# A change to a kernel

A Trainium2 kernel in raw Bass. Each change is traced through the code before it is run; then its result is given, and at the end why.

## The inputs

From the reference program:

~~~python
D_MODEL = 1024
BATCH = 1
SEQ = 1024
DEPTH = 2
N_EVEN = (DEPTH + 1) // 2
N_ODD = DEPTH // 2
DN_ALPHA = (2.0 * DEPTH) ** 0.25
DN_BETA = (8.0 * DEPTH) ** -0.25
RNN_WIDTH = D_MODEL // 2
RNN_HEADS = 8
RNN_HEAD_DIM = RNN_WIDTH // RNN_HEADS
CONV_WIDTH = 4
RG_C = 8.0
MLA_HEADS = 8
MLA_NOPE = 64
MLA_ROPE = 32
MLA_V = 64
MLA_Q_RANK = D_MODEL // 4
MLA_KV_RANK = D_MODEL // 8
MLA_WIDTH = MLA_HEADS * MLA_V
ROPE_THETA = 10000.0
Q_BLOCK = 128
AB_WIDTH = RNN_WIDTH + MLA_WIDTH
AB_IN = RNN_WIDTH + AB_WIDTH + MLA_Q_RANK + MLA_KV_RANK + MLA_ROPE
SSD_INNER = 2 * D_MODEL
SSD_HEAD_DIM = 64
SSD_HEADS = SSD_INNER // SSD_HEAD_DIM
SSD_GROUPS = 4
SSD_STATE = 128
SSD_CHUNK = 128
SSD_CONV_DIM = SSD_INNER + 2 * SSD_GROUPS * SSD_STATE
SSD_IN = SSD_INNER + SSD_CONV_DIM + SSD_HEADS
DEPTH_2 = 1
MIX_WIDTH = D_MODEL
ATTN_WIDTH = MIX_WIDTH // 2
SSM_WIDTH = MIX_WIDTH - ATTN_WIDTH
HEAD_DIM = 64
N_HEADS = ATTN_WIDTH // HEAD_DIM
BLOCK = 128
SSM_GROUP = 16
D_FF = 2816
def setup_inputs(seed=0):
    out = dict(first_inputs(seed))
    for name, value in second_inputs(seed + 1).items():
        if name != "x":
            out[name + "_2"] = value
    return out
def setup_inputs(seed=0):
    import zlib
    import numpy as np
    out = dict(_drawn_inputs(seed))
    spreads = {}
    factors = {'ab_conv_b': 2.693,
     'ab_gate_a_b': 8.0,
     'ab_gate_x_b': 8.0,
     'mla_q_norm': 8.0,
     'mla_kv_norm': 8.0,
     'ssd_conv_b': 4.148,
     'a_re_2': 200.0,
     'b_glu_2': 23.167,
     'ffn2_post_g_2': 3.542,
     'a_im_2': 33.296,
     'log_dt_2': 37.944,
     'b_re_2': 45.32,
     'b_im_2': 46.936,
     'c_re_2': 45.472,
     'c_im_2': 46.256}
    for name, (base, spread) in spreads.items():
        noise = np.random.default_rng([zlib.crc32(name.encode()), seed]).standard_normal(out[name].shape)
        drawn = base * np.exp(spread * noise) if base else spread * noise
        out[name] = __import__('jax').numpy.asarray(drawn.astype(out[name].dtype))
    for name, factor in factors.items():
        out[name] = (out[name] * factor).astype(out[name].dtype)
    return out
~~~

## The kernel

This version passes the check below. Parts that the changes do not touch are left out, as marked.

~~~python
import math
from contextlib import ExitStack
import numpy as np
import concourse.bass as bass
from concourse import mybir
F32 = mybir.dt.float32
F32R = mybir.dt.float32r
I32 = mybir.dt.int32
ALU = mybir.AluOpType
ACT = mybir.ActivationFunctionType
P = 128
SEQ = 1024
D = 1024
KT = D // P
TT = SEQ // P
HALF = 512
RNN = 512
MLA_HEADS, NOPE, ROPE = 8, 64, 32
# ... lines 19 to 21 left out
DN_ALPHA = 4.0 ** 0.25
# ... lines 23 to 35 left out
B_IN = 0
# ... lines 37 to 73 left out
class Steps:
    def __init__(self, eng, sem):
        self.eng, self.sem, self.n, self.i, self.per = eng, sem, 0, None, 0
    def __call__(self, ins):
        self.n += 1
        ins.then_inc(self.sem, 1)
        return self.n
    def wait(self, mark=None):
        k = self.n if mark is None else mark
        self.eng.wait_ge(self.sem, k if self.i is None else k + self.i * self.per)
    def link(self, ins):
        self(ins)
        self.wait()
# ... lines 87 to 95 left out
def _build(nc, ctx, ins, out):
# ... lines 97 to 105 left out
    WH = at("WH", 8, [P, 2, 1024], F32R)
    WL = at("WL", 16, [P, 2, 1024], F32R)
    IDENT = at("IDENT", 24, [P, P])
# ... lines 109 to 114 left out
    EP = at("EP", 29.65625, [P, 24])
    EDX = at("EDX", 29.75, [P, TT, SSD_HEADS])
    CDEC = at("CDEC", 30.75, [P, TT, SSD_HEADS])
    ACC = at("ACC", 32, [P, KT, SEQ])
    XH = at("XH", 64, [P, KT, SEQ], F32R)
    XL = at("XL", 96, [P, KT, SEQ], F32R)
# ... lines 121 to 126 left out
    XIN = at("XIN", 128, [P, TT, D])
# ... lines 128 to 133 left out
    POSI = at("POSI", 200, [P, SEQ], I32)
# ... lines 135 to 225 left out
    PS = [ctx.enter_context(nc.psum_tensor(f"PS{k}", [P, 1024], F32)) for k in range(2)]
    PA = ctx.enter_context(nc.psum_tensor("PA", [P, 1024], F32))
    PB = ctx.enter_context(nc.psum_tensor("PB", [P, 1024], F32))
# ... lines 229 to 236 left out
    W_LO = [sem(f"w_lo{s}") for s in range(2)]
    BLOCK_DONE = [sem(f"block_done{s}") for s in range(2)]
# ... lines 239 to 242 left out
    def load_block(sp, b, src, cols=1024, i=None, per=0, kt=KT, view=None):
        s, n = b % 2, times(b, i, per)
        if i is not None or n > 1:
            sp.wait_ge(W_LO[s], n - 1)
        for dst, part in (view(WS[:, s]) if view else [(WS[:, s, 0:cols].rearrange("p (k c) -> p k c", k=kt), src)]):
            sp.dma_start(dst, part).then_inc(W_LOADED[s], 16)
    def split_hi(act, b, i=None, per=0, cols=1024):
        if b >= B_END:
            return
        s, n = b % 2, times(b, i, per)
        act.wait_ge(W_LOADED[s], load_count(b, i, per))
        if i is not None or n > 1:
            act.wait_ge(BLOCK_DONE[s], n - 1)
        nc.scalar.activation(WH[:, s, 0:cols], WS[:, s, 0:cols], ACT.Copy).then_inc(W_HI[s], 1)
    def split_lo(dve, b, i=None, per=0, cols=1024):
        if b >= B_END:
            return
        s, n = b % 2, times(b, i, per)
        dve.wait_ge(W_HI[s], n)
        nc.vector.tensor_tensor(WL[:, s, 0:cols], WS[:, s, 0:cols], WH[:, s, 0:cols].bitcast(F32),
                                ALU.subtract).then_inc(W_LO[s], 1)
    LO_H, HI_H = slice(0, HALF), slice(HALF, SEQ)
    KR_BLOCK = B_IN + 15
# ... lines 266 to 271 left out
    def half(h):
        return slice(0, SEQ) if h is None else slice(h * HALF, (h + 1) * HALF)
    def block_products(pe, b, hi, lo, kt=KT, i=None, per=0, after=None, width=P, h=None, ks=None):
        s, n = b % 2, times(b, i, per)
        ks = range(kt) if ks is None else ks
        if ks[0] == 0:
            pe.wait_ge(W_LO[s], n)
            if i is not None or n > 1:
                pe.wait_ge(PS_READ[s], n - 1)
        for k in ks:
            if after:
                after(k)
            terms = [(WH, hi), (WH, lo), (WL, hi)]
            for j, (w, x) in enumerate(terms):
                for c in ([half(0), half(1)] if h is None else [half(h)]):
                    last = nc.tensor.matmul(PS[s][0:width, c], w[:, s, k * width:(k + 1) * width], x[:, k, c],
                                            start=(k == 0 and j == 0), stop=(k == kt - 1 and j == 2))
        if ks[-1] == kt - 1:
            last.then_inc(BLOCK_DONE[s], 1)
# ... lines 291 to 298 left out
    def norm_squares(act, name, x, wait=None, i=None, bufs=T):
        turn, sq0, kts = NORM[name]
        d_sq = 0 if i is None else i * kts
        for k in range(kts):
            if wait:
                wait(k)
# ... lines 305 to 307 left out
    def norm_rstd(act, steps, name, n, eps, i=None, bufs=T):
        turn, sq0, kts = NORM[name]
        act.wait_ge(SUMMED, sq0 + kts + (0 if i is None else i * kts))
        steps.link(nc.scalar.activation(bufs[0][:], PA[:], ACT.Ln, bias=EP[:, eps:eps + 1], scale=1.0 / n))
        nc.scalar.activation(bufs[1][:], bufs[0][:], ACT.Exp, scale=-0.5).then_inc(RSTD, 1)
    def norm_rows(pe, name, i=None, bufs=T):
        turn, sq0, kts = NORM[name]
        d_sq = 0 if i is None else i * kts
        for k in range(kts):
            pe.wait_ge(SQ, sq0 + k + 1 + d_sq)
            for h in range(2):
                last = nc.tensor.matmul(PA[:, h * HALF:(h + 1) * HALF], ONES[:], bufs[k % 2][:, h * HALF:(h + 1) * HALF],
                                        start=(k == 0), stop=(k == kts - 1))
            last.then_inc(SUMMED, 1)
    X_OK = sem("x_parts")
    AX_STORED, AX_LOADED = sem("scaled_x_stored"), sem("scaled_x_loaded")
    CONST, VECS = sem("constants"), sem("vectors_loaded")
    EPS6, EPS5 = 0, 1
    def const_pool(pool, st):
        ms = nc.gpsimd.memset
        for tile in (IDENT, CMASK):
            st(ms(tile[:], 0.0))
        st(ms(ONES[:], 1.0))
        st(ms(SM[:], 0.0))
        st(ms(EP[:, 0:1], 1e-6))
        st(ms(EP[:, 1:2], 1e-5))
        st(ms(EP[:, 2:3], 0.5))
        st.wait()
        sel = nc.gpsimd.affine_select
        st(sel(out=IDENT[:], in_=IDENT[:], compare_op=ALU.not_equal, fill=1.0, base=0, pattern=[[-1, P]], channel_multiplier=1))
# ... lines 338 to 343 stand in the diff
                c = NOPE + 16 * half + k
# ... lines 345 to 351 stand in the diff
        for name, src in (("conv_b", "ab_conv_b"), ("ga_b", "ab_gate_a_b"), ("gx_b", "ab_gate_x_b"), ("lam", "ab_lambda"),
                          ("qn", "mla_q_norm"), ("kvn", "mla_kv_norm"), ("ln1_g", "ab_ln_g"), ("ln1_b", "ab_ln_b"),
                          ("ln2_g", "ssd_ln_g"), ("ln2_b", "ssd_ln_b"), ("f1_pre", "ffn1_pre_g_2"),
                          ("f1_post", "ffn1_post_g_2"), ("m_pre", "mix_pre_g_2"), ("m_post", "mix_post_g_2"),
                          ("f2_pre", "ffn2_pre_g_2"), ("f2_post", "ffn2_post_g_2"), ("dsk", "d_skip_2"), ("bglu", "b_glu_2")):
            yield vec(name, 0, VEC[name][1]), rows(ins[src][0])
        for g in range(SSD_GROUPS):
            for c0, n, ch in ((0, 4, g * GW), (4, 1, SSD_INNER + g * P), (5, 1, SSD_INNER + SSD_GROUPS * P + g * P)):
                yield (vec("ssd", 34 * g + 4 * c0, 4 * n).rearrange("p (t k) -> p t k", k=4),
                       ins["ssd_conv_w"][0][:, ch:ch + n * P].rearrange("k (t p) -> p t k", p=P))
                yield vec("ssd", 34 * g + 24 + c0, n), rows(ins["ssd_conv_b"][0][ch:ch + n * P])
# ... lines 363 to 372 stand in the diff
    VECS1 = sem("first_vectors_loaded")
    N_VECS1 = 16 * 9
    N_VECS = 16 * (len(list(vec_parts())) - 8)
    XLD = [sem(f"x_tile_loaded{s}") for s in range(TT)]
    XTURNED, XHI, XCOP = sem("x_tile_turned"), sem("x_tile_hi"), sem("x_tile_copied")
    PAB = (PA, PB)
# ... lines 379 to 406 stand in the diff
    C3 = float(np.float32(2 * math.pi - C1 - C2))
    PI_LOW = 3.1415925
    def wrap(st, r, k, x, turns):
        v = nc.vector
        st.link(v.tensor_scalar(k, x, INV2PI, turns, ALU.mult, ALU.add))
        st.link(v.tensor_scalar(k, k, MAGIC, None, ALU.add))
# ... lines 413 to 433 left out
    RR = slice(NOPE, NOPE + ROPE)
    RS_ = slice(NOPE + ROPE, P)
    w_ab = ins["ab_w_in"][0].rearrange("(k p) c -> p k c", p=P)
    def in1_cols(j):
        return j * P if j < 4 else (RNN + 1024 + (j - 4) * P if j < 7 else RNN + (j - 7) * P)
    def kr_view(ws):
        w = ws.rearrange("p (k c) -> p k c", k=KT)
        c0 = AB_IN - ROPE
        for r in range(4):
            for half in range(2):
                src = c0 + 16 * (half if r % 2 == 0 else 1 - half)
                yield w[:, :, 32 * r + 16 * half:32 * r + 16 * half + 16], w_ab[:, :, src:src + 16]
# ... lines 446 to 456 stand in the diff
        v = nc.vector
        lam = vec("lam", 0, 4)
        if part == 0:
            dve.wait_ge(ROPE_F, 1)
            st.link(v.tensor_copy(SM[:, 300:302], PB[:, 0:2]))
            st.link(v.tensor_copy(COS[RR], POSI[RR]))
            st.link(v.tensor_scalar(T[2][RR], COS[RR], SM[RR, 300:301], None, ALU.mult))
            wrap(st, SIN[RR], PB[RR], T[2][RR], 0.0)
        elif part == 1:
            wrap(st, COS[RR], PB[RR], T[2][RR], 0.25)
# ... lines 467 to 478 left out
    def rope_scalar(act, part):
# ... lines 480 to 483 left out
        else:
            act.wait_ge(SMALL_V, LAM_ABS)
            nc.scalar.activation(SM[:, 272:276], SM[:, 260:264], ACT.Exp, scale=-1.0).then_inc(SMALL_A, 1)
    def conv(st, dst, b, taps, bias, last_sem):
        v, src = nc.vector, PS[b % 2]
        st.link(v.tensor_scalar(dst, src[:], taps(3), bias, ALU.mult, ALU.add))
        for d in range(1, 4):
            i_ = v.scalar_tensor_tensor(dst[:, d:], src[:, :SEQ - d], taps(3 - d), dst[:, d:], ALU.mult, ALU.add)
            if d < 3:
                st.link(i_)
# ... lines 494 to 502 stand in the diff
                rg_tensor(pe, RG_AT[j])
            if j == 9:
                pe.wait_ge(RG_SCALAR, rg_gated(1))
                norm_rows(pe, "q", bufs=LB)
            if j == 11:
                pe.wait_ge(RSTD, 1)
                norm_rows(pe, "kv", bufs=LB)
    def in1_scalar(act, st):
        for j in range(16):
            b = B_IN + j
            if 7 <= j < 15:
                if j == 13:
                    act.wait_ge(QN, 3)
                act.wait_ge(BLOCK_DONE[b % 2], times(b))
                nc.scalar.activation(G[:, j - 7], PS[b % 2][:], ACT.Silu).then_inc(PS_READ[b % 2], 1)
            if j == 15:
                rg_roots(act, 2)
                act.wait_ge(BLOCK_DONE[b % 2], times(b))
                act.wait_ge(SMALL_V, ROPE_R)
                nc.scalar.activation(T[2][RR], PS[b % 2][RS_], ACT.Copy).then_inc(SMALL_A, 1)
            split_hi(act, b + 2)
# ... lines 524 to 541 left out
    def in1_vector(dve, st):
        dve.wait_ge(VECS1, N_VECS1)
        for j in range(16):
            b = B_IN + j
            if j < 7:
                dve.wait_ge(BLOCK_DONE[b % 2], times(b))
            if j < 4:
                conv(st, Y[:, j], b, lambda k: vec("conv_w", 4 * j + k), vec("conv_b", j), PS_READ[b % 2])
            elif j < 7:
                nc.vector.tensor_copy(Y[:, j], PS[b % 2][:]).then_inc(PS_READ[b % 2], 1)
            elif j == 15:
                rg_scan(dve, st, 2)
                dve.wait_ge(BLOCK_DONE[b % 2], times(b))
                st(nc.vector.tensor_tensor(Y[RR, 7], PS[b % 2][RR], COS[RR], ALU.mult))
# ... lines 556 to 558 left out
            split_lo(dve, b + 2)
# ... lines 560 to 572 left out
    BDZ, BDL = sem("gate_weights_zeroed"), sem("gate_weights_loaded")
    RGP, RG_SCALAR, RG_VECTOR = (sem(n) for n in ("rg_products", "rg_by_scalar", "rg_by_vector"))
    def rg_gated(t):
        return 10 * (t // 2) + 2 * (t % 2) + 2
    def rg_decayed(t):
        return 10 * (t // 2) + 4 + 2 * (t % 2) + 2
# ... lines 579 to 585 stand in the diff
    def rg_loads(sp):
        sp.wait_ge(BDZ, 1)
        for k, name in enumerate(("ab_gate_a_w", "ab_gate_x_w")):
            w = ins[name][0].rearrange("(t r) i j -> r i t j", r=2)
            for r in range(2):
                sp.dma_start(BD[64 * r:64 * r + 64, k, :, 64 * r:64 * r + 64], w[r]).then_inc(BDL, 16)
    def rg_tensor(pe, t):
        if t == 0:
            pe.wait_ge(BDL, 64)
            pe.wait_ge(SMALL_V, ROPE_R)
            pe.wait_ge(PS_READ[(B_IN + 3) % 2], times(B_IN + 3))
            pe.wait_ge(PS_READ[(B_IN + 2) % 2], times(B_IN + 2))
# ... lines 598 to 601 left out
        for k in range(2):
            for h in range(2):
                last = nc.tensor.matmul(PAB[k][:, h * HALF:(h + 1) * HALF], BD[:, k, t], Y[:, t, h * HALF:(h + 1) * HALF],
                                        start=True, stop=True)
            last.then_inc(RGP, 1)
    def rg_gates(act, t):
        if t == 2:
            act.wait_ge(RG_VECTOR, 4)
        for k, (dst, b) in enumerate(((RGR, "ga_b"), (RGI, "gx_b"))):
            act.wait_ge(RGP, 2 * t + k + 1)
            nc.scalar.activation(dst[:, t % 2], PAB[k][:], ACT.Sigmoid, bias=vec(b, t)).then_inc(RG_SCALAR, 1)
    def rg_decay(act, t):
# ... lines 614 to 617 left out
        nc.scalar.activation(RGAA[:, t % 2], RGR[:, t % 2], ACT.Exp, scale=c).then_inc(RG_SCALAR, 1)
        act.wait_ge(RG_SCALAR, rg_decayed(t) - 1)
        nc.scalar.activation(RGR[:, t % 2], RGR[:, t % 2], ACT.Tanh, scale=c).then_inc(RG_SCALAR, 1)
    def rg_roots(act, t0):
        for t in (t0, t0 + 1):
            act.wait_ge(RG_VECTOR, 4 * (t // 2) + t % 2 + 1)
            nc.scalar.activation(RGR[:, t % 2], RGR[:, t % 2], ACT.Sqrt, scale=-1.0).then_inc(RG_SCALAR, 1)
# ... lines 625 to 630 left out
    def rg_scan(dve, st, t0):
        v = nc.vector
        for t in (t0, t0 + 1):
# ... lines 634 to 636 left out
    class Attention:
# ... lines 638 to 643 left out
        def score_cols(self, qb):
            a = HALF if qb in (1, 3) else 0
            return slice(a, a + (qb + 1) * P)
        def scores(self, pe, v):
# ... lines 648 to 654 left out
            for c in range(0, qb + 1, 4):
                m = min(4, qb + 1 - c)
                for s in range(2):
                    last = nc.tensor.matmul(PS[s][:, a + c * P:a + (c + m) * P], self.queries(p, s)[:, qb * P:(qb + 1) * P],
                                            self.keys(p, s)[:, c * P:(c + m) * P], start=True, stop=True)
            last.then_inc(SCORED, 1)
        def turn(self, pe, v, s, c):
# ... lines 662 to 666 left out
            for kb in range(4 * c, min(4 * c + 4, qb + 1)):
                last = nc.tensor.transpose(PA[:, s * HALF + (kb - 4 * c) * P:s * HALF + (kb - 4 * c + 1) * P],
                                           PP[:, s, kb * P:(kb + 1) * P], IDENT[:])
            last.then_inc(TURNED[s], 1)
        def weigh(self, pe, v):
# ... lines 672 to 676 left out
            for kb in range(qb + 1):
                for s in range(2):
                    last = nc.tensor.matmul(PB[HD * s:HD * s + HD, HALF + (qb % 4) * P:HALF + (qb % 4 + 1) * P], self.values(p, s, kb),
                                            PT[u % 2][:, s, kb * P:(kb + 1) * P], start=(kb == 0), stop=(kb == qb))
            last.then_inc(WEIGHTED, 1)
        def norm_turn(self, pe, p):
# ... lines 683 to 687 left out
            nc.tensor.transpose(PB[0:16, 0:P], SUMS[:, 16 * (g % 2):16 * (g % 2) + 16], IDENT[:]).then_inc(NORM_T, 1)
# ... lines 689 to 730 left out
        def copy_out(self, eng, v, s, c):
            u, qb = self.u0 + v, v % TT
            eng.wait_ge(TURNED[s], self.chunks(u) + c + 1)
            if u >= 2:
                eng.wait_ge(WEIGHTED, u - 1)
# ... lines 736 to 758 left out
        def vector(self, dve, st, v0, v1):
            tv = nc.vector
            for v in range(v0, v1 + 2):
                if v < v1:
# ... lines 763 to 765 left out
                    for s in range(2):
# ... lines 767 to 772 left out
                        tv.tensor_scalar(SM[:, 8 + k:9 + k], SM[:, k:k + 1], -self.scale, None, ALU.mult).then_inc(NEG_MAX, 1)
# ... lines 774 to 797 left out
        def norm_vector(self, dve, p, part):
            g = self.g0 + p
            if part == 0:
                dve.wait_ge(NORM_T, g + 1)
                nc.vector.tensor_copy(ROWS[:], PB[0:16, 0:P]).then_inc(NORM_C, 1)
# ... lines 803 to 826 left out
    mla.scale = MLA_SCALE
    w_uq = ins["mla_w_uq"][0].rearrange("(k p) c -> p k c", p=P)
    w_ukv = ins["mla_w_ukv"][0]
    def q_norm_vector(dve, st):
        dve.wait_ge(VECS, N_VECS)
# ... lines 832 to 839 left out
    def mla_loads(sp, st):
# ... lines 841 to 852 left out
        sp.dma_start(ACC[:], XRES.rearrange("k p t -> p k t")).then_inc(AX_LOADED, 16)
    def head_weights(sp, i, s):
# ... lines 855 to 858 left out
        sp.dma_start(WK[:, s], w_ukv[:, bass.ds(2 * P * i + P * s, NOPE)]).then_inc(WQL[s], 16)
# ... lines 860 to 869 left out
        bank, order = chunk_bank(i, c), chunk_order(i)
# ... lines 871 to 891 left out
    def project_scalar(act, i, c):
        bank, h, t = chunk_bank(i, c), half(c % 2), (i + 1) % 2
        act.wait_ge(QKP, 6 * i + chunk_order(i).index(c) + 1)
        if c < 4:
            nc.scalar.activation(QT[t][0:NOPE, c // 2, h], bank[0:NOPE], ACT.Copy)
            nc.scalar.activation(RTMP[RR, c // 2, h], bank[RS_], ACT.Copy).then_inc(QKC, 1)
        else:
            nc.scalar.activation(KTT[t][0:NOPE, 0, h], bank[0:NOPE], ACT.Copy)
            nc.scalar.activation(KTT[t][0:NOPE, 1, h], bank[NOPE:P], ACT.Copy).then_inc(QKC, 1)
# ... lines 901 to 904 left out
        bank, h, t, s = chunk_bank(i, c), half(c % 2), (i + 1) % 2, c // 2
# ... lines 906 to 950 left out
    def mla_scalar(act):
# ... lines 952 to 954 left out
        for t in range(TT):
            act.wait_ge(VPROD, t + 1)
            nc.scalar.activation(VTOK[:, t], PA[:, half(t % 2)], ACT.Copy).then_inc(VCOP, 1)
# ... lines 958 to 974 left out
    def gate1_vector(dve, st):
        for k in range(KT):
# ... lines 977 to 980 left out
            if k >= 2:
                dve.wait_ge(X_OK, TT + k - 1)
# ... lines 983 to 990 left out
    def gate1_lo(dve, k):
        dve.wait_ge(XHI, TT + k + 1)
        nc.vector.tensor_tensor(HL[:, k], T[k % 2][:], HH[:, k].bitcast(F32), ALU.subtract).then_inc(X_OK, 1)
    def gate1_scalar(act):
        for k in range(KT):
            act.wait_ge(GHI, k + 1)
            nc.scalar.activation(HH[:, k], T[k % 2][:], ACT.Copy).then_inc(XHI, 1)
# ... lines 998 to 1001 left out
    def out1_tensor(pe):
        for m in range(KT):
            block_products(pe, B_OUT + m, HH, HL, after=(lambda k: pe.wait_ge(X_OK, TT + k + 1)) if m == 0 else None)
    def acc_vector(dve, st, b0, turn):
        for m in range(KT):
            b = b0 + m
            dve.wait_ge(BLOCK_DONE[b % 2], times(b))
            nc.vector.tensor_tensor(ACC[:, m], ACC[:, m], PS[b % 2][:], ALU.add).then_inc(PS_READ[b % 2], 1)
# ... lines 1010 to 1026 left out
    def ln_vector(dve, st, turn, name, g, split):
        v = nc.vector
        for h in range(2):
            c = half(h)
            dve.wait_ge(MROW, 2 * turn + h + 1)
            for k in range(KT):
                v.scalar_tensor_tensor(ACC[:, k, c], PB[:, c], -1.0 / D, ACC[:, k, c], ALU.mult, ALU.add).then_inc(LN_VECTOR, 1)
        for h in range(2):
            c = half(h)
            dve.wait_ge(RSTD, NORM[name][0] + h + 1)
            for k in range(KT + 2):
                if k < KT:
                    v.scalar_tensor_tensor(ACC[:, k, c], ACC[:, k, c], vec(g, k), T[1][:, c], ALU.mult, ALU.mult).then_inc(LN_VECTOR, 1)
                if k >= 2 and split:
                    dve.wait_ge(LNB, 2 * KT * h + 2 * k - 2)
                    v.tensor_tensor(XL[:, k - 2, c], ACC[:, k - 2, c], XH[:, k - 2, c].bitcast(F32), ALU.subtract).then_inc(X_OK, 1)
                elif k >= 2 and h == 0:
                    pre_low(dve, 0, 0, k - 2)
        if split:
            for k in range(KT):
                if k == 0:
                    dve.wait_ge(X_OK, 4 * KT)
                st(v.tensor_scalar(ACC[:, k], ACC[:, k], DN_ALPHA, None, ALU.mult))
    def ln_tensor(pe, turn, name):
        sq0 = NORM[name][1]
        pe.wait_ge(LN_VECTOR, LN_TURN * turn + MSUM + 1)
        for h in range(2):
            nc.tensor.matmul(PB[:, half(h)], ONES[:], T[2][:, half(h)], start=True, stop=True).then_inc(MROW, 1)
        for h in range(2):
            for k in range(KT):
                pe.wait_ge(SQ, sq0 + KT * h + k + 1)
                nc.tensor.matmul(PA[:, half(h)], ONES[:], SQB[:, k, half(h)], start=(k == 0), stop=(k == KT - 1)).then_inc(SUMMED, 1)
    def ln_square(act, turn, h, k):
        act.wait_ge(LN_VECTOR, LN_TURN * turn + CEN + KT * h + k + 1)
        nc.scalar.activation(SQB[:, k, half(h)], ACC[:, k, half(h)], ACT.Square).then_inc(SQ, 1)
    def ln_rstd(act, st, name, h):
# ... lines 1063 to 1065 left out
        nc.scalar.activation(T[1][:, c], T[0][:, c], ACT.Exp, scale=-0.5).then_inc(RSTD, 1)
    def ln_bias(act, turn, b, h, k, done):
        act.wait_ge(LN_VECTOR, LN_TURN * turn + LNS + KT * h + k + 1)
        nc.scalar.activation(ACC[:, k, half(h)], ACC[:, k, half(h)], ACT.Identity, bias=vec(b, k)).then_inc(done, 1)
    def ln_scalar(act, st, turn, name, b, split):
# ... lines 1071 to 1076 left out
        for h in range(2):
            if h == 1 and not split:
                pre_rstd(act, st, 0, 0)
            for k in range(KT):
# ... lines 1081 to 1083 left out
                if split:
                    act.wait_ge(LNB, 2 * KT * h + 2 * k + 1)
                    nc.scalar.activation(XH[:, k, half(h)], ACC[:, k, half(h)], ACT.Copy).then_inc(LNB, 1)
# ... lines 1087 to 1094 left out
    def row_products(pe, b, k, h, width, last):
# ... lines 1096 to 1099 left out
        if last:
            i_.then_inc(BLOCK_DONE[s], 1)
    def dt_tensor(pe, part):
        if part == 0:
            first = SSD_AT[0, "in", 0]
            for b in (B_DT, first):
                pe.wait_ge(W_LO[b % 2], times(b))
                pe.wait_ge(PS_READ[b % 2], times(b) - 1)
            for h in range(2):
                late = KT // 2 * h
                for k in range(KT + late):
                    if k < KT:
                        pe.wait_ge(X_OK, 2 * KT + KT * h + k + 1)
# ... lines 1113 to 1130 left out
    def dt_vector(dve, st, part):
# ... lines 1132 to 1134 left out
        if part == 0:
            dve.wait_ge(BLOCK_DONE[B_DT % 2], times(B_DT))
            v.tensor_copy(DTR[0:SSD_HEADS], PS[B_DT % 2][0:SSD_HEADS]).then_inc(PS_READ[B_DT % 2], 1)
# ... lines 1138 to 1145 left out
        elif part == 2:
# ... lines 1147 to 1151 left out
            st.wait()
            v.scalar_tensor_tensor(ADT[:], DTT[:], -1.0, vec("alog", 0, 32).unsqueeze(1).broadcast_to([P, TT, SSD_HEADS]),
                                   ALU.mult, ALU.mult).then_inc(SMALL_V, 1)
        else:
# ... lines 1156 to 1158 left out
            v.tensor_copy(EP[:, 3:4], EP[:, 0:1]).then_inc(SMALL_V, 1)
    def dt_scalar(act, part):
        if part == 0:
            split_hi(act, B_DT + 2, cols=cols_of(B_DT + 2))
        elif part == 1:
            act.wait_ge(SMALL_V, DTX)
            nc.scalar.activation(DTE_[:], DTE_[:], ACT.Exp, scale=-1.0).then_inc(SMALL_A, 1)
            a = vec("alog", 0, 32)
            nc.scalar.activation(a, a, ACT.Exp).then_inc(SMALL_A, 1)
        else:
# ... lines 1169 to 1171 left out
            nc.scalar.activation(CSROW[:].rearrange("p a l -> p (a l)"), PB[:, HALF:HALF + 2 * P], ACT.Copy).then_inc(SMALL_A, 1)
# ... lines 1173 to 1294 left out
    def ssd_scan_tensor(pe, g):
        pe.wait_ge(SCOPY, 5 * g + 5)
        pe.wait_ge(SSILU, 6 * g + 6)
        for c in range(TT):
            n = TT * g + c
            tok = slice(c * P, (c + 1) * P)
            if c:
                pe.wait_ge(SMR, n)
            nc.tensor.matmul(PB[:, 0:P], BT[:, tok], CT[:, tok], start=True, stop=True).then_inc(SCB, 1)
            if c:
                pe.wait_ge(SPREV, 7 * g + c)
                nc.tensor.matmul(PA[:, 0:GW], CT[:, tok], PREV[:], start=True, stop=True).then_inc(SYO, 1)
            if c < TT - 1:
                pe.wait_ge(SXDD, 7 * g + c + 1)
                nc.tensor.matmul(PA[:, HALF:HALF + GW], BTOK[:, c], XDD[c % 2][:], start=True, stop=True).then_inc(SST, 1)
# ... lines 1310 to 1317 left out
    def ssd_scalar(act, st):
# ... lines 1319 to 1324 left out
        for g in range(SSD_GROUPS):
# ... lines 1326 to 1335 left out
            for c in range(TT):
                if c < TT - 1:
                    ssd_decay(act, g, c + 1)
                if c % 2 == 0:
                    b = SSD_AT[g, "z", c // 2]
                    act.wait_ge(BLOCK_DONE[b % 2], times(b))
# ... lines 1342 to 1565 left out
        nc.scalar.activation(r, r, ACT.Exp, scale=-0.5).then_inc(Q_RSTD, 1)
# ... lines 1567 to 1679 left out
    QUADS = 2 * FFN_QUADS
# ... lines 1681 to 1743 left out
        last = (b0 + 4 * FFN_HEAD - 2, b0 + 4 * FFN_HEAD - 1)
# ... lines 1745 to 1768 left out
    def quads_pool(pool, turn, b0):
# ... lines 1770 to 1773 left out
        n0 = 7 * (QUADS * turn + QUADS - 1)
# ... lines 1775 to 1961 left out
    def ffn_hidden(dve, turn, b, f, h, last):
# ... lines 1963 to 1966 left out
        dve.wait_ge(BLOCK_DONE[g], times(b))
        v.tensor_tensor(T[0][:, d], PS[g][:, c], RPRE[:, c], ALU.mult).then_inc(PS_READ[g], 1)
        if not last:
            split_lo(dve, b + 2)
        dve.wait_ge(BLOCK_DONE[u], times(b + 1))
        if n >= 2:
            dve.wait_ge(HEAD_STORED[f % 2], 64 * turn + 16 * (n // 2))
        v.tensor_tensor(T[1][:, d], PS[u][:, c], RPRE[:, c], ALU.mult).then_inc(PS_READ[u], 1)
# ... lines 1975 to 1979 left out
    def quads_vector(dve, st, turn, n, b0):
# ... lines 1981 to 1996 left out
        def scaled(m, h, by):
            x = rows[:, 2 * m + h]
            return tt(x, x, by, ALU.mult)
# ... lines 2000 to 2027 left out
        st.wait()
# ... lines 2029 to 2033 left out
        if s == 1:
            st.wait()
# ... lines 2036 to 2038 left out
        last = scaled(1, 0, r[0] if s == 0 else U3S[:])
        last.then_inc(GATE_OK, 1) if s == 0 else st(last)
        lo(A22)
        if not more:
            st.wait()
# ... lines 2044 to 2048 left out
        st.wait()
        scaled(0, 1, r[1] if s == 0 else U2S[:]).then_inc(GATE_OK if s == 0 else HID_OK, 1)
# ... lines 2051 to 2056 left out
    def ffn_vector(dve, st, turn, b0):
# ... lines 2058 to 2081 left out
        for part in range(2):
            for m in range(KT):
                b = out_block(b0, part, m)
                dve.wait_ge(BLOCK_DONE[b % 2], times(b))
                ps = PS[b % 2][:]
                (v.tensor_copy(ACC[:, m], ps) if part == 0 else v.tensor_tensor(ACC[:, m], ACC[:, m], ps, ALU.add)).then_inc(PS_READ[b % 2], 1)
# ... lines 2088 to 2135 left out
    def mix_scalar(act, st):
# ... lines 2137 to 2143 left out
        for j in range(16):
# ... lines 2145 to 2147 left out
            if 9 <= j < 13:
                act.wait_ge(MVT, j - 8)
                nc.scalar.activation(MV[:, :, (j - 9) * P:(j - 8) * P], PAB[(j - 9) % 2][:].rearrange("p (t c) -> p t c", t=TT),
                                     ACT.Copy).then_inc(MVC, 1)
            if j == 6:
                act.wait_ge(S5_PRODUCTS, S5CT + 1)
                for r in range(2):
                    src = PA[0:64].rearrange("p (k q r c) -> p k q r c", k=2, q=S5_Q, r=2)[:, :, :, r]
                    nc.scalar.activation(CC[64 * r:64 * r + 64], src, ACT.Copy).then_inc(S5_COPIES, 1)
            if j == 15:
                act.wait_ge(SMALL_V, MULT1)
                nc.scalar.activation(LOGC[:], PA[:], ACT.Ln).then_inc(SMALL_A, 1)
# ... lines 2160 to 2163 left out
    def mix_vector(dve, st):
        tt = nc.vector.tensor_tensor
        for h in range(2):
            dve.wait_ge(Q_RSTD, 2 + h + 1)
            for j in range(MIX_HEAD):
                b, c = mix_block(j, h), half(h)
                dve.wait_ge(BLOCK_DONE[b % 2], times(b))
                tt(mix_dst(j)[:, c], PS[b % 2][:, c], RPRE[:, c], ALU.mult).then_inc(PS_READ[b % 2], 1)
# ... lines 2172 to 2174 left out
        for j in range(16):
            b = mix_block(j)
            if j >= MIX_HEAD:
                dve.wait_ge(BLOCK_DONE[b % 2], times(b))
# ... lines 2179 to 2206 left out
    dil.scale = DIL_SCALE
# ... lines 2208 to 2210 left out
    def multiplicity(dve, st):
# ... lines 2212 to 2223 left out
        v.tensor_scalar(PB[:], PB[:], 1.0, -1.0, ALU.min, ALU.add).then_inc(SMALL_V, 1)
# ... lines 2225 to 2277 left out
    def s5_rate_loads(eng):
        ld = lambda d, s: eng.dma_start(d, s, allow_slow_non_contiguous=True).then_inc(S5L, 16)
# ... lines 2280 to 2284 left out
    def s5_parameter_loads(eng):
        eng.wait_ge(SPILLED, 64)
        eng.wait_ge(XLO_OK, 4 * KT)
        ld = lambda d, s: eng.dma_start(d, s, allow_slow_non_contiguous=True).then_inc(S5L, 16)
# ... lines 2289 to 2291 left out
    def s5_inputs_pool(pool, st):
# ... lines 2293 to 2304 left out
        nc.gpsimd.tensor_copy(EP[:, 4:5], EP[:, 0:1]).then_inc(S5POOL, 1)
    def s5_loads(eng):
        eng.dma_start(U_D.rearrange("(i p) t -> p i t", p=P), MU[:]).then_inc(UD, 16)
        eng.wait_ge(S5_PRODUCTS, S5GT + 4)
        nc.gpsimd.memset(TOE[:], 0.0).then_inc(S5POOL, 1)
        toe_loads(eng)
    def u_loads(eng):
        eng.wait_ge(WEIGHTED, 64)
        eng.wait_ge(OUT_READ, 16)
        eng.wait_ge(UD, 16)
        u = U_D.rearrange("(g c) (j n) -> j c g n", c=S5_CH, j=S5_T)
        for j in range(S5_T):
            eng.dma_start(UG[16 * j:16 * j + 16], u[j]).then_inc(UGL, 16)
    def toe_loads(eng):
        eng.wait_ge(S5POOL, 3)
        for h in range(2):
            g = slice(16 * h, 16 * h + 16)
            eng.wait_ge(S5_COPIES, S5KC + 2 * h + 2)
            for j in range(S5_T):
                eng.dma_start(TOE[16 * j:16 * j + 16, g, 16 * j:], K0S[0:16, g, 0:P - 16 * j]).then_inc((UD, S5TOE)[h], 16)
    def y_stores(eng, k):
        y = Y_D.rearrange("(g c) (j n) -> j c g n", c=S5_CH, j=S5_T)
        g = slice(8 * k, 8 * k + 8)
        eng.wait_ge(S5_COPIES, S5YC + 2 * k + 2)
        for j in range(S5_T):
            eng.dma_start(y[j][:, g], UG[16 * j:16 * j + 16, g]).then_inc(YD, 16)
    def y_load(eng, k):
        eng.wait_ge(YD, 16 * S5_T * (k + 1))
        eng.dma_start(S5Y[:, k], Y_D[k * P:(k + 1) * P]).then_inc(S5YL[k], 16)
# ... lines 2334 to 2341 left out
    def s5_rates_scalar(act, n):
# ... lines 2343 to 2345 left out
        else:
            act.wait_ge(SMALL_V, S5R)
            for dst, src, f, sc in ((EX, XX, ACT.Exp, 1.0), (EM, XX, ACT.Tanh, 0.5), (SN, RED, ACT.Sin, 1.0), (CM, KK, ACT.Sin, 1.0)):
                nc.scalar.activation(dst, src, f, scale=sc).then_inc(SMALL_A, 1)
    def s5_rates(dve, st, n):
# ... lines 2351 to 2358 left out
        def turns(h, ms):
# ... lines 2360 to 2363 left out
            for m in ms:
# ... lines 2365 to 2368 left out
                else:
                    v.tensor_copy(EP[:, 3:4], EP[:, 0:1]).then_inc(S5P, 1)
        if n == 0:
# ... lines 2372 to 2376 left out
            v.tensor_copy(EP[:, 3:4], EP[:, 0:1]).then_inc(SMALL_V, 1)
# ... lines 2378 to 2397 left out
    def s5_outputs(dve, st, i):
# ... lines 2399 to 2415 left out
        nc.vector.scalar_tensor_tensor(im, im, -1.0, CTMP[:], ALU.mult, ALU.subtract).then_inc(S5P, 1)
    def s5_powers(dve, st, part):
# ... lines 2418 to 2444 left out
        else:
            for k in range(2 * part - 4, min(2 * part - 2, S5_T + 1)):
                cmul(st, (PW[:, 0, k], PW[:, 1, k]), (PW[:, 0, k - 1], PW[:, 1, k - 1]), (PW[:, 0, 1], PW[:, 1, 1]), W1)
            if part == 6:
                for k in range(S5_T):
                    L(v.tensor_copy(RPW[:, :, k], PW[:, :, S5_T - 1 - k]))
                v.tensor_copy(EP[:, 3:4], EP[:, 0:1]).then_inc(SMALL_V, 1)
    def s5_vector(dve, st):
# ... lines 2453 to 2468 left out
        for k in range(4):
# ... lines 2470 to 2477 left out
            v.tensor_copy(EP[:, 3:4], EP[:, 0:1]).then_inc(S5_RESULTS, 1)
# ... lines 2479 to 2481 left out
        for k in range(4):
# ... lines 2483 to 2485 left out
            tt(ZL[:, k], ZF[:, k], ZH[:, k].bitcast(F32), ALU.subtract).then_inc(S5_RESULTS, 1)
        for m in range(4):
            b = B_GLU + m
            dve.wait_ge(PS_READ[b % 2], times(b))
            tt(ACC[:, 4 + m], ZF[:, m], T[m % 2][:], ALU.mult).then_inc(S5_RESULTS, 1)
            split_lo(dve, b + 2, cols=cols_of(b + 2))
        dve.wait_ge(S5_RESULTS, S5GLU + 4)
        for k in range(KT):
            dve.wait_ge(S5ACT, S5MIXED + k + 1)
            tt(XL[:, k], ACC[:, k], XH[:, k].bitcast(F32), ALU.subtract).then_inc(S5_RESULTS, 1)
        tail_vector(dve, 2, False)
    def s5_scalar(act, st):
        for k in range(4):
            act.wait_ge(S5_PRODUCTS, S5GT + k + 1)
            nc.scalar.activation(GIN[:, 4 * k:4 * k + 4].rearrange("p q r m -> p (q r m)"), PAB[k % 2][:], ACT.Copy).then_inc(S5_COPIES, 1)
        for k in range(4):
            act.wait_ge(S5_PRODUCTS, S5K + k + 1)
            nc.scalar.activation(s5_half(K0S, k)[0:16], s5_bank(k)[0:16], ACT.Copy).then_inc(S5_COPIES, 1)
        def copy_y(k):
            for r in range(2):
# ... lines 2506 to 2508 left out
                nc.scalar.activation(dst, src, ACT.Copy).then_inc(S5_COPIES, 1)
        def gelu(k):
# ... lines 2511 to 2513 left out
            nc.scalar.activation(ZH[:, k], ZF[:, k], ACT.Copy).then_inc(S5ACT, 1)
# ... lines 2515 to 2526 left out
        for m in range(4):
            b = B_GLU + m
            act.wait_ge(BLOCK_DONE[b % 2], times(b))
            if m >= 2:
                act.wait_ge(S5_RESULTS, S5GLU + m - 1)
            nc.scalar.activation(T[m % 2][:], PS[b % 2][:], ACT.Sigmoid, bias=vec("bglu", m)).then_inc(PS_READ[b % 2], 1)
            split_hi(act, b + 2, cols=cols_of(b + 2))
        for k in range(KT):
            if k >= 4:
                act.wait_ge(S5_RESULTS, S5GLU + k - 3)
            nc.scalar.activation(XH[:, k], ACC[:, k], ACT.Copy).then_inc(S5ACT, 1)
        tail_scalar(act, st, 2)
    def s5_tensor(pe):
# ... lines 2540 to 2590 left out
        for m in range(4):
            block_products(pe, B_GLU + m, ZH, ZL, kt=4, after=(lambda k: pe.wait_ge(S5_RESULTS, S5YZ + 2 * k + 2)) if m == 0 else None)
        tail_tensor(pe, 2, XH, XL, KT, lambda k: pe.wait_ge(S5_RESULTS, MIXL + k + 1))
    def s5_sync(sp):
        wg = ins["w_glu_2"][0].rearrange("(k p) c -> p k c", p=P)
        for b in (mix_block(14), mix_block(15)):
            sp.wait_ge(BLOCK_DONE[b % 2], times(b))
# ... lines 2598 to 2616 left out
        wo = ins["w_mix_out_2"][0].rearrange("(k p) c -> p k c", p=P)
# ... lines 2618 to 2620 left out
    OUT_BANKS = (PB, PB, PB, PB, PB, PS[0], PS[1], PA)
    def out_turn(pe, t):
# ... lines 2623 to 2630 left out
        for k in range(KT):
            last = nc.tensor.transpose(OUT_BANKS[t][:, k * P:(k + 1) * P], ACC[:, k, t * P:(t + 1) * P], IDENT[:])
        last.then_inc(FTURN, 1)
    def out_copy(act, t):
        act.wait_ge(FTURN, t + 1)
        nc.scalar.activation(OB[:, t], OUT_BANKS[t][:], ACT.Copy).then_inc(FCOPY, 1)
# ... lines 2637 to 2653 left out
    def _(sp):
# ... lines 2655 to 2659 left out
        ffn_sync(sp, 0, B_FFN1, ins["ffn1_w_in_2"][0], ins["ffn1_w_out_2"][0])
        mix_sync(sp)
        s5_sync(sp)
        ffn_sync(sp, 1, B_FFN2, ins["ffn2_w_in_2"][0], ins["ffn2_w_out_2"][0])
# ... lines 2664 to 2666 left out
        st = Steps(pool, sem("pool_steps"))
# ... lines 2668 to 2698 left out
        mix_tensor(pe)
        dil_tensor(pe)
        s5_tensor(pe)
        ffn_tensor(pe, 1, B_FFN2)
        out_tensor(pe)
    @block.scalar
# ... lines 2705 to 2712 stand in the diff
        splits_scalar(act, B_OUT, KT)
        ln_scalar(act, st, 0, "ln1", "ln1_b", True)
        ssd_scalar(act, st)
        ln_scalar(act, st, 1, "ln2", "ln2_b", False)
        ffn_scalar(act, st, 0, B_FFN1)
        mix_scalar(act, st)
        dil_scalar(act)
        s5_scalar(act, st)
        ffn_scalar(act, st, 1, B_FFN2)
        out_scalar(act, st)
    @block.vector
# ... lines 2724 to 2731 stand in the diff
        dve.wait_ge(AX_LOADED, 16)
        acc_vector(dve, st, B_OUT, 0)
        ln_vector(dve, st, 0, "ln1", "ln1_g", True)
        ssd_vector(dve, st)
        ln_vector(dve, st, 1, "ln2", "ln2_g", False)
        ffn_vector(dve, st, 0, B_FFN1)
# ... lines 2738 to 2742 left out
def kernel(**inputs):
# ... lines 2744 to 2746 left out
    arrays, ins = {}, {}
    for name, value in inputs.items():
        a = np.ascontiguousarray(value)
        arrays[f"in_{name}_dram"] = a
        ins[name] = nc.dram_tensor(f"in_{name}_dram", a.shape, mybir.dt.from_np(a.dtype), kind="ExternalInput").ap()
    out = nc.dram_tensor("out_dram", (1, SEQ, D), F32, kind="ExternalOutput").ap()
    build(nc, ins, out)
    result = run_bass_kernel_spmd(nc, [arrays], core_ids=[0])
    return result.results[0]["out_dram"]
~~~

## The check

Each version is built for the chip and then run in the instruction-level simulator with its race detector on. The run must end, and the outputs must be finite and agree with the reference within bounds. A version can fail by a data race, a semaphore race, a deadlock, NaN or inf, wrong values, a read of memory that it has not written, or a refusal by the build. The simulator fills memory that was never written with NaN and refuses most reads of bytes that still belong to an earlier tile.

## Change 1, to the kernel above

~~~diff
--- before.py
+++ after.py
@@ -338,6 +338,8 @@
         st(sel(out=CMASK[:], in_=CMASK[:], compare_op=ALU.is_ge, fill=NEG, base=0, pattern=[[-1, P]], channel_multiplier=1))
         st(sel(out=GT[:], in_=ONES[:], compare_op=ALU.is_gt, fill=0.0, base=0, pattern=[[-1, P]], channel_multiplier=1))
         st(sel(out=LE[:], in_=ONES[:], compare_op=ALU.is_ge, fill=0.0, base=0, pattern=[[1, P]], channel_multiplier=-1))
+        st.wait()
+        ms(EP[:, 20:21], 0.0).then_inc(CONST, 1)
         for k in range(ROPE // 2):
             f = float(np.float32(10000.0) ** np.float32(-2.0 * k / ROPE))
             for half, sign in ((0, -1.0), (1, 1.0)):
@@ -345,7 +347,7 @@
                 st(ms(SM[0:1, c:c + 1], f))
                 st(ms(SM[0:1, P + c:P + c + 1], sign))
         st.wait()
-        ms(EP[:, 20:21], 0.0).then_inc(CONST, 1)
+        ms(EP[:, 21:22], 0.0).then_inc(CONST, 1)
     def vec_loads():
         rows = lambda a: a.rearrange("(k p) -> p k", p=P)
         yield vec("conv_w", 0, 16).rearrange("p (t k) -> p t k", k=4), ins["ab_conv_w"][0].rearrange("k (t p) -> p t k", p=P)
@@ -363,10 +365,12 @@
             yield vec("ssd", 34 * g + 30, 4), rows(ins["ssd_norm"][0][g * GW:(g + 1) * GW])
         for name, src in (("dtb", "ssd_dt_bias"), ("alog", "ssd_a_log"), ("ssd_d", "ssd_d")):
             yield vec(name, 0, SSD_HEADS), ins[src].broadcast_to([P, SSD_HEADS])
-    def vecs_sync(eng):
-        eng.dma_start(POSI[NOPE:NOPE + ROPE, :], ins["positions"].broadcast_to([ROPE, SEQ])).then_inc(VECS1, 16)
+    def vecs_sync(eng, n0, n1):
+        if n0 == 0:
+            eng.dma_start(POSI[NOPE:NOPE + ROPE, :], ins["positions"].broadcast_to([ROPE, SEQ])).then_inc(VECS1, 16)
         for n, (d, s) in enumerate(vec_parts()):
-            eng.dma_start(d, s, allow_slow_non_contiguous=True).then_inc(VECS1 if n < 8 else VECS, 16)
+            if n0 <= n < n1:
+                eng.dma_start(d, s, allow_slow_non_contiguous=True).then_inc(VECS1 if n < 8 else VECS, 16)
     def vec_parts():
         for dst, src in vec_loads():
             yield from [(dst[:, t], src[:, t]) for t in range(dst.shape[1])] if len(dst.shape) == 3 else [(dst, src)]
@@ -379,28 +383,58 @@
     def x_sync(sp):
         for t in range(TT):
             sp.dma_start(XIN[:, t], ins["x"][0, t * P:(t + 1) * P, :]).then_inc(XLD[t], 16)
+    X_PS = (PA, PB, PS[0], PS[1], PA, PB, PA, PB)
+    def x_turn(pe, t):
+        pe.wait_ge(XLD[t], 16)
+        if t >= 4:
+            free = t - 3 if t < 6 else t - 1
+            pe.wait_ge(X_OK, free)
+            pe.wait_ge(XCOP, free)
+        for k in range(KT):
+            last = nc.tensor.transpose(X_PS[t][:, k * P:(k + 1) * P], XIN[:, t, k * P:(k + 1) * P], IDENT[:])
+        last.then_inc(XTURNED, 1)
+    def x_tile(t):
+        return X_PS[t][:].rearrange("p (k c) -> p k c", k=KT)
+    def x_products(pe, j, h):
+        if h == 0:
+            pe.wait_ge(W_LO[j], 1)
+        for k in range(KT):
+            for i, (w, x) in enumerate(((WH, XH), (WH, XL), (WL, XH))):
+                last = nc.tensor.matmul(PS[j][:, half(h)], w[:, j, k * P:(k + 1) * P], x[:, k, half(h)],
+                                        start=(k == 0 and i == 0), stop=(k == KT - 1 and i == 2))
+        if h == 1:
+            last.then_inc(BLOCK_DONE[j], 1)
     def x_tensor(pe):
         pe.wait_ge(CONST, 1)
-        for t in range(TT):
-            pe.wait_ge(XLD[t], 16)
-            if t >= 2:
-                pe.wait_ge(X_OK, t - 1)
-            for k in range(KT):
-                last = nc.tensor.transpose(PAB[t % 2][:, k * P:(k + 1) * P], XIN[:, t, k * P:(k + 1) * P], IDENT[:])
-            last.then_inc(XTURNED, 1)
+        for t in range(6):
+            x_turn(pe, t)
+        pe.wait_ge(X_OK, 4)
+        pe.wait_ge(XCOP, 4)
+        x_products(pe, 0, 0)
+        for t in (6, 7):
+            x_turn(pe, t)
+        x_products(pe, 1, 0)
+        pe.wait_ge(X_OK, TT)
+        for j in range(2):
+            x_products(pe, j, 1)
     def x_scalar(act):
         for t in range(TT):
-            act.wait_ge(XCOP, 2 * t + 1)
-            nc.scalar.activation(XH[:, :, t * P:(t + 1) * P], ACC[:, :, t * P:(t + 1) * P], ACT.Copy).then_inc(XHI, 1)
+            tok = slice(t * P, (t + 1) * P)
+            act.wait_ge(XTURNED, t + 1)
+            nc.scalar.activation(XH[:, :, tok], x_tile(t), ACT.Copy).then_inc(XHI, 1)
+            nc.scalar.activation(ACC[:, :, tok], x_tile(t), ACT.Copy, scale=DN_ALPHA).then_inc(XCOP, 1)
+            if t == 3:
+                split_hi(act, 0)
+                split_hi(act, 1)
     def x_vector(dve, st):
         for t in range(TT):
             tok = slice(t * P, (t + 1) * P)
             dve.wait_ge(XTURNED, t + 1)
-            nc.vector.tensor_copy(ACC[:, :, tok], PAB[t % 2][:].rearrange("p (k c) -> p k c", k=KT)).then_inc(XCOP, 1)
             dve.wait_ge(XHI, t + 1)
-            nc.vector.tensor_tensor(XL[:, :, tok], ACC[:, :, tok], XH[:, :, tok].bitcast(F32), ALU.subtract).then_inc(X_OK, 1)
-            dve.wait_ge(X_OK, t + 1)
-            nc.vector.tensor_scalar(ACC[:, :, tok], ACC[:, :, tok], DN_ALPHA, None, ALU.mult).then_inc(XCOP, 1)
+            nc.vector.tensor_tensor(XL[:, :, tok], x_tile(t), XH[:, :, tok].bitcast(F32), ALU.subtract).then_inc(X_OK, 1)
+            if t == 3:
+                split_lo(dve, 0)
+                split_lo(dve, 1)
     MAGIC, INV2PI = 12582912.0, 1.0 / (2.0 * math.pi)
     C1 = 6.28125
     C2 = float(np.float32(np.floor((2 * math.pi - C1) * 2 ** 20) / 2 ** 20))
@@ -446,11 +480,15 @@
     def in1_sync(sp):
         for j in range(15):
             if j == 2:
-                vecs_sync(sp)
+                vecs_sync(sp, 0, 8)
             load_block(sp, B_IN + j, w_ab[:, :, in1_cols(j):in1_cols(j) + P])
+            if 3 <= j < 9:
+                vecs_sync(sp, 8 + N_VECS // 16 * (j - 3) // 6, 8 + N_VECS // 16 * (j - 2) // 6)
         load_block(sp, KR_BLOCK, None, view=kr_view)
     def rope_tensor(pe):
         pe.wait_ge(X_OK, TT)
+        pe.wait_ge(XCOP, TT)
+        pe.wait_ge(CONST, 2)
         nc.tensor.matmul(PB[:, 0:1], SM[0:1, 0:P], ONES[0:1, 0:1], start=True, stop=True)
         nc.tensor.matmul(PB[:, 1:2], SM[0:1, P:2 * P], ONES[0:1, 0:1], start=True, stop=True).then_inc(ROPE_F, 1)
     def rope_vector(dve, st, part):
@@ -494,9 +532,9 @@
         i_.then_inc(last_sem, 1)
     RG_AT = {7: 0, 8: 1, 12: 2, 13: 3}
     def in1_tensor(pe):
-        pe.wait_ge(X_OK, TT)
         for j in range(16):
-            block_products(pe, B_IN + j, XH, XL)
+            if j >= 2:
+                block_products(pe, B_IN + j, XH, XL)
             if j == 1:
                 rope_tensor(pe)
             if j in RG_AT:
@@ -579,7 +617,7 @@
     def rg_rooted(t):
         return 10 * (t // 2) + 8 + t % 2 + 1
     def rg_pool(pool):
-        pool.wait_ge(XCOP, 2 * TT)
+        pool.wait_ge(XCOP, TT)
         pool.dma_start(XRES.rearrange("k p t -> p k t"), ACC[:]).then_inc(AX_STORED, 16)
         pool.wait_ge(AX_STORED, 16)
         nc.gpsimd.memset(BD[:], 0.0).then_inc(BDZ, 1)
@@ -2705,8 +2743,6 @@
     def _(act):
         st = Steps(act, sem("act_steps"))
         x_scalar(act)
-        split_hi(act, 0)
-        split_hi(act, 1)
         in1_scalar(act, st)
         mla_scalar(act)
         gate1_scalar(act)
@@ -2724,8 +2760,6 @@
     def _(dve):
         st = Steps(dve, sem("dve_steps"))
         x_vector(dve, st)
-        split_lo(dve, 0)
-        split_lo(dve, 1)
         in1_vector(dve, st)
         mla_vector(dve, st)
         gate1_vector(dve, st)
~~~

### Trace

1. Hunks, in order.
- `const_pool`: a `st.wait()` and a first `CONST` increment on `EP[:, 20:21]` before the frequency memsets. The second increment is on `EP[:, 21:22]`.
- `vecs_sync`: takes a range `n0, n1`. It touches `VECS1`, `VECS` and `POSI`.
- x stage: `X_PS` uses PA, PB, PS[0] and PS[1]. The products of block 0 start between transposes, and ScalarE writes both XH and the scaled ACC from PSUM. `XCOP` now counts 8, not 16. The first splits move to t == 3.
- `in1_sync`: spreads the vector loads over j = 3..8.
- `rope_tensor`: gains waits on `XCOP` and `CONST`.
- `in1_tensor`: skips the products for j < 2.
- `rg_pool`: waits `XCOP` TT.
- Scalar and vector blocks: the old splits are removed.

2. Constants. Are IDENT and ONES complete at `CONST` 1? The new `st.wait()` follows the `st(...)` calls of all the selects and precedes the first `CONST` increment, so GpSimd has completed them. The SM row entries come later. Their reader is `rope_tensor`, which now has `pe.wait_ge(CONST, 2)`, and the second increment follows another `st.wait()`. Column 21 lies inside the 24 columns of EP. No printed line uses it otherwise, though lines left out might.

3. Transposes. Tiles 0..3 take PA, PB, PS[0] and PS[1], with no earlier content to protect.
- t = 4 has free = 1 and overwrites PA. `X_OK` 1 and `XCOP` 1 mean both readers of tile 0 finished.
- t = 5 has free = 2, which covers tile 1 in PB.
- t = 6 has free = 5, which covers tile 4 in PA.
- t = 7 has free = 6, which covers tile 5 in PB.

ScalarE is strict FIFO, and `XCOP` sits on its second read of the tile. The slot arithmetic holds.

4. First products. `x_products(pe, 0, 0)` writes the first 2 KiB bank of PS[0] after `X_OK` 4 and `XCOP` 4, so tiles 2 and 3 have been read out of both PS tensors. It reads XH and XL for tokens 0..511. XL is covered by `X_OK` 4. XH is covered because VectorE waited `XHI` t + 1 before each `X_OK` increment. Blocks 0 and 1 wait `W_LO[0]` and `W_LO[1]` at 1. Half 1 needs tokens 512..1023, and `pe.wait_ge(X_OK, TT)` precedes it.

Each half is its own bank with its own start, at k = 0 and i = 0. The open group of PS[0] half 0 is finished before half 1 begins, so no bits are cleared under an open sum. All 24 terms are issued per half. `BLOCK_DONE[j]` is incremented once, on the last matmul of half 1, and matmuls complete in program order. Block 2 then waits `PS_READ[0]` 1, as its `times` of 2 requires.

5. Can the moved splits deadlock?
- SP issues the eight x loads and load blocks 0 and 1 without a wait.
- ScalarE at t = 3 needs only `W_LOADED`, then increments `W_HI`. VectorE at t = 3 needs `W_HI` and increments `W_LO`.
- TensorE has by then issued tiles 4 and 5, which needed counts of 1 and 2, and waits on `X_OK` 4 and `W_LO[0]`.
- Tiles 6 and 7 need counts 5 and 6, which come from tiles 4 and 5 already transposed.

Every chain ends. The removed `split_hi`/`split_lo` calls reappear once each, so `W_HI` and `W_LO` totals match.

6. Vector loads. `vec_parts` splits `conv_w` into 4 parts; `conv_b`, `ga_b`, `gx_b` and `lam` complete 8. With the positions that is 9 increments of 16, matching `N_VECS1`. For the rest, let M = `N_VECS // 16`. The ranges run 8 + M·0//6 to 8 + M·1//6 at j = 3, and end at 8 + M at j = 8, with shared endpoints and no gap. Each wait on `VECS` that is printed asks for the full total. Does SP reach j = 8 before VectorE needs it? Load 8 needs `W_LO[0]` 4, from `split_lo` of block 6 in trip j = 4. The q norm depends on `norm_rows` at TensorE j = 9, so no cycle shows. Where `q_norm_vector` is called is left out.

7. ACC and its spill. ScalarE writes `ACC[:, :, tok]` from PSUM with scale `DN_ALPHA`, the value the old VectorE pass produced. GpSimd waits `XCOP` 8, which now means all eight ACC slices are written; no other printed wait uses `XCOP`. The unscaled x is no longer needed in ACC, since XL subtracts from `x_tile(t)` directly. That subtraction has one PSUM tensor and one SBUF tensor, so the rule of at most one PSUM tensor input on VectorE is met. A Copy ACTIVATE with an immediate scale is within func(scale·in + bias).

8. Concurrent PSUM access. After the XH activation, `XHI` frees VectorE to read `x_tile(t)`, while ScalarE runs the ACC activation on the same two banks and all quadrants. Nothing orders these two. In bytes they are both reads, so no value depends on their order. The Trainium skill's PSUM page states that ScalarE and VectorE reads of one bank and quadrant collide on the chip, with an error and wrong data. Does the passing code show such a pair? At j == 15 the two engines read the same two banks of one PS tensor, but in quadrants 3 and 2, which the page allows. So nothing printed shows that the check tolerates this pair. This remains open: it is a true hardware hazard, but whether the race detector counts two reads is not shown.

9. Rope and reuse. `rope_tensor` writes PB column 0 while tile 7 was in PB. `X_OK` 8 and `XCOP` 8 cover both readers, and tile 6 in PA likewise for `rg_tensor` later on the same queue. XIN is read by transposes issued before `BLOCK_DONE[0]` on one in-order queue, so writes gated by block completion cannot reach it early. BD's memset waits on the stored ACC, after `XCOP` 8 and therefore after every transpose. `X_OK` and `XHI` still end at 8, so later waits of TT + k stay aligned.

10. Weighing. Counts, slots, loads and values all close. The riskiest new access is VectorE's read of `x_tile(t)` beside ScalarE's second read. Its overwriting by tile t = 4..7 is closed by the paired waits on `X_OK` and `XCOP`, yet the read against read stays unordered. If the check models that collision, the forecast would be a bank conflict met at tile 0. Since neither read changes memory, a pass is the likelier forecast.

Verdict before the run: it passes the check (chance of passing: 66 in 100).

### Result

The version failed with a data race.

~~~text
PsumBankConflict: PSUM bank conflict (core 0): DVE READ(PA) and the earlier Activation READ(PA) both use PSUM bank 4, partitions 0-31, and nothing orders them: the earlier instruction is Activation instruction #2 and engine DVE is only synchronized with Activation instructions through #1.
Prior Instruction I-17691 : ACT Activation out=[dt.float32@ACC_62_set:[[8192, 128], [1024, 8], [1, 128]]] in=[dt.float32@PA_set:[[1024, 128], [1, 1024]], 0, 1.4142135623730951, 0] func=ActivationFunctionType.Copy  update:S[x_tile_copied]++1
Current Instruction I-21455 : DVE TensorTensor wait:S[x_tile_hi]>=1 out=[dt.float32r@XL_64_set:[[8192, 128], [1024, 8], [1, 128]]] in=[dt.float32@PA_set:[[1024, 128], [1, 1024]], dt.float32@XH_63_set:[[8192, 128], [1024, 8], [1, 128]]] op=AluOpType.subtract  update:S[x_parts]++1
~~~

## Trying a fix

Step 8 found this: DVE's subtract read PA after `x_tile_hi` 1, synchronized only through Activation #1, while Activation #2, the scaled copy to ACC, also reads PSUM bank 4, partitions 0-31. The repair orders that second read before VectorE's; its own increment, `XCOP`, does so for every tile.

~~~diff
--- before.py
+++ after.py
@@ -432,4 +432,5 @@
             dve.wait_ge(XTURNED, t + 1)
             dve.wait_ge(XHI, t + 1)
+            dve.wait_ge(XCOP, t + 1)
             nc.vector.tensor_tensor(XL[:, :, tok], x_tile(t), XH[:, :, tok].bitcast(F32), ALU.subtract).then_inc(X_OK, 1)
             if t == 3:
~~~

`XCOP` t + 1 comes from ScalarE's last read of tile t, so VectorE then reads alone; ScalarE's next tile lies in another PSUM tensor, and reuse waits for both readers. No cycle arises: ScalarE needs nothing from VectorE for tiles 0 to 3 or the first splits, and TensorE turns tile 4 after counts of 1. No total changes. The remaining risk is a second fault in left-out users of `CONST`, `VECS` or `EP` column 21. Chance of passing: 85 in 100.

The patched version passed the check.

The run confirms that ordering ScalarE's scaled copy before VectorE's subtract clears the conflict on all eight tiles, and the check met no second fault. It cures the fault. The two reads of one tile no longer overlap, while ScalarE may still go on to the next tile. With `XCOP` awaited, the kept `XHI` wait adds no order. The run does not show the patched version on a chip, where it was not run.

## Why change 1 failed

The rule, from the Trainium skill's PSUM page, is that two engines need an order on one bank × quadrant even when both only read. Before the change, only VectorE's `tensor_copy` read `PAB[t % 2]`, and ScalarE took XH from ACC in SBUF. On a chip, the page reports, overlapping reads raised `PSUM_COLLISION` and mostly returned wrong data. This kernel was not run on one.

The trace in hindsight. Step 8 found the pair and the page's rule, then left it open because "whether the race detector counts two reads is not shown". Step 10 turned that into a pass with "Since neither read changes memory", which looks only at bytes.

The removed lines pointed the other way: they gave each PSUM tile a single reader. Step 7 accepted the moved reads by the limit of one PSUM tensor input on VectorE, which says nothing about two engines. Step 10's "Counts, slots, loads and values all close" also overreaches, since colliding reads on the chip mostly return wrong data.

Step 7's "no other printed wait uses `XCOP`" is false: `x_turn`, `x_tensor` and `rope_tensor` wait on it, as steps 3, 4 and 9 use. The slots of step 3, the total of `XCOP`, and step 6's count for block 8's load and nine `VECS1` increments hold.

To carry over. When a change makes ScalarE and VectorE both read a PSUM tile directly, put an order, in either direction, between every two accesses that the two engines make to one bank × quadrant; two reads conflict too. An increment on the first of one engine's two reads does not cover the second.
